# Load buffering for the row-wise infinity norm rebuilt as one shared ring, with a new tail schedule and in-ring partial maxima

A Trainium2 kernel in Tile, reviewed for correctness before it was run.

## The reference

~~~python
import numpy as np
def setup_inputs():
    rows = 8192
    cols = 8192
    return {
        "x": np.random.randn(rows, cols).astype(np.float32),
    }
def reference(
    x: np.ndarray,
) -> np.ndarray:
    return np.linalg.norm(x, ord=np.inf, axis=1)
import numpy as _np_drawn
_drawn = setup_inputs
def setup_inputs():
    _np_drawn.random.seed(21931611)
    return _drawn()
~~~

## The kernel before

This version passed the check below.

~~~python
import copy
import logging
logging.getLogger("concourse").setLevel(logging.ERROR)
from contextlib import ExitStack
import concourse.bass as bass
import concourse.tile as tile
from concourse import bass_utils, mybir
from concourse._compat import with_exitstack
F32 = mybir.dt.float32
X = mybir.AxisListType.X
TAIL = [
    [12672, 3712],
    [4992, 11392],
    [7040, 9344],
    [9344, 7040],
    [3584, 6784, 6016],
    [3968, 4224, 4736, 3456],
    [4096, 3584, 3200, 2944, 2560],
]
LAST = (
    [(0, w) for w in (2176, 1792, 1792, 1664)]
    + [(1, w) for w in (1664, 1408, 1280, 1152, 1024, 896)]
    + [(0, 768), (1, 768)]
)
HEAD, STEP = 32, 8
def segments(loads, cols):
    out, at = [], 0
    for i, w in enumerate(loads):
        end = at + w
        while at < end:
            r = at // cols
            to = min(end, (r + 1) * cols)
            out.append((i, r, at - r * cols, to - at))
            at = to
    return out
def start_first_load_early(nc):
    sp = mybir.EngineType.SP
    first, *rest = nc.main_func.blocks
    for block in rest:
        insts = block.instructions
        for i, ins in enumerate(insts):
            if ins.engine == sp and type(ins).__name__ == "InstDMACopy":
                assert not ins.sync_info.on_wait
                moved = insts[i]
                block.instructions = insts[:i] + insts[i + 1 :]
                head = first.instructions
                at = next(k for k, h in enumerate(head) if h.engine == sp)
                first.instructions = head[:at] + [moved] + head[at:]
                return
def clear_range(nc, clear, first, last):
    instr = list(clear.instr)
    assert instr[13:15] == [clear.ant_dict["range_first"], clear.ant_dict["range_last"]]
    instr[13:15] = [first, last]
    return mybir.InstISA(
        isa_opcode=clear.isa_opcode,
        instr=instr,
        op_name=clear.op_name,
        ant_dict=clear.ant_dict | {"range_first": first, "range_last": last},
        ant_isa_is_sequencer_only=clear.ant_isa_is_sequencer_only,
        verify=clear.verify,
        name=nc.get_next_instruction_name(),
        engine=clear.engine,
        ins=[],
        outs=[],
    )
def finish_on_pool(nc):
    sp, pool = mybir.EngineType.SP, mybir.EngineType.Pool
    body, end = nc.main_func.blocks[-2:]
    last_store = [
        i
        for i in body.instructions
        if i.engine == sp and type(i).__name__ == "InstDMACopy"
    ][-1]
    lane = last_store.sync_info.on_update[0].id
    insts = end.instructions
    src = next(i for i in insts if i.engine == sp)
    assert type(src).__name__ == "InstDrain" and not src.sync_info.on_update
    at = next(k for k, i in enumerate(insts) if type(i).__name__ == "InstISA")
    drain, clear = insts[at - 1], insts[at]
    assert drain.engine == clear.engine == pool
    assert type(drain).__name__ == "InstDrain"
    assert not (drain.sync_info and drain.sync_info.on_wait)
    met = {}
    for i in body.instructions:
        for s in i.sync_info.on_wait if i.sync_info else []:
            met[s.id] = max(met.get(s.id, 0), s.wait_value)
    waits = [s for s in src.sync_info.on_wait if met.get(s.id, 0) < s.wait_value]
    last = [s for s in waits if s.id == lane]
    others = [s for s in waits if s.id != lane]
    assert len(last) == 1 and clear.ant_dict["mode"] == 1
    def wait(waits, updates):
        return mybir.InstEventSemaphore(
            name=nc.get_next_instruction_name(),
            engine=pool,
            ins=[],
            outs=[],
            sync_info=mybir.SyncInfo(on_wait=waits, on_update=updates),
        )
    lo, hi = clear.ant_dict["range_first"], clear.ant_dict["range_last"]
    tail = [wait([s], []) for s in others]
    for a, b in ((lo, lane - 1), (lane + 1, hi)):
        if a <= b:
            tail.append(clear_range(nc, clear, a, b))
    reset = mybir.SyncUpdate(
        sync_type="semaphore",
        id=lane,
        ant_name=last[0].ant_name,
        update_mode="sem-sub-imm",
        update_value=last[0].wait_value,
    )
    tail.append(wait(last, [reset]))
    end.instructions = [i for i in insts[: at - 1] if i.name != src.name] + tail
def rewait(i, waits):
    return copy.replace(
        i,
        sync_info=mybir.SyncInfo(
            on_wait=waits, on_update=list(i.sync_info.on_update)
        ),
    )
def drop_implied_waits(nc):
    sp, dve = mybir.EngineType.SP, mybir.EngineType.DVE
    body = nc.main_func.blocks[-2]
    insts = list(body.instructions)
    counter, seen, upto = None, {}, []
    for i in insts:
        if i.engine != dve or i.sync_info is None:
            continue
        for s in i.sync_info.on_wait:
            assert s.sync_type == "semaphore" and s.wait_mode == "sem-ge-imm"
            seen[s.id] = max(seen.get(s.id, 0), s.wait_value)
        for s in i.sync_info.on_update:
            assert s.update_mode in ("sem-inc", "sem-add-imm")
            assert counter in (None, s.id)
            counter = s.id
            upto += [dict(seen)] * s.update_value
    behind, total = {}, {}
    for n, i in enumerate(insts):
        if i.sync_info is None:
            continue
        waits = i.sync_info.on_wait
        own = max([s.wait_value for s in waits if s.id == counter], default=0)
        if type(i).__name__ == "InstDMACopy":
            (up,) = i.sync_info.on_update
            total[up.id] = total.get(up.id, 0) + up.update_value
            behind[up.id, total[up.id]] = own
            if i.engine == sp and own and len(waits) > 1:
                known = upto[own - 1]
                insts[n] = rewait(
                    i,
                    [
                        s
                        for s in waits
                        if s.id == counter or s.wait_value > known.get(s.id, 0)
                    ],
                )
        elif i.engine == dve and own and len(waits) > 1:
            past = max(behind.get((s.id, s.wait_value), 0) for s in waits)
            if past >= own:
                insts[n] = rewait(i, [s for s in waits if s.id != counter])
    body.instructions = insts
def clear_partials_early(nc):
    pool = mybir.EngineType.Pool
    main, (*_, body, end) = nc.main_func.blocks[0], nc.main_func.blocks
    (clear,) = [i for i in body.instructions if type(i).__name__ == "InstMemset"]
    assert clear.engine == pool and not clear.sync_info.on_wait
    (up,) = clear.sync_info.on_update
    for block in (body, end):
        block.instructions = [
            i
            if i.sync_info is None or all(s.id != up.id for s in i.sync_info.on_wait)
            else rewait(i, [s for s in i.sync_info.on_wait if s.id != up.id])
            for i in block.instructions
            if i.name != clear.name
        ]
    clear = copy.replace(clear, sync_info=mybir.SyncInfo(on_wait=[], on_update=[]))
    head = list(main.instructions)
    at = next(
        k
        for k, i in enumerate(head)
        if i.engine == pool and type(i).__name__ == "InstDrain"
    )
    main.instructions = head[:at] + [clear] + head[at:]
def open_without_vector(nc):
    dve, pool = mybir.EngineType.DVE, mybir.EngineType.Pool
    main = nc.main_func.blocks[0]
    out = []
    for i in main.instructions:
        kind = type(i).__name__
        if i.engine == dve and kind in ("InstDrain", "InstEventSemaphore"):
            continue
        if i.engine == pool and kind == "InstEventSemaphore":
            waits = [
                copy.replace(s, wait_value=s.wait_value - 1)
                for s in i.sync_info.on_wait
            ]
            updates = [
                copy.replace(s, update_value=s.update_value - 1)
                for s in i.sync_info.on_update
            ]
            assert all(s.update_value == 3 for s in updates)
            i = copy.replace(
                i, sync_info=mybir.SyncInfo(on_wait=waits, on_update=updates)
            )
        out.append(i)
    main.instructions = out
@with_exitstack
def kernel_body(
    ctx: ExitStack,
    tc: tile.TileContext,
    x: bass.AP,
    out: bass.AP,
    G: int = 4,
    B: int = 2,
    BUFS: int = 3,
    PAD: int = 256,
    LINE: int = 128,
):
    nc = tc.nc
    P = nc.NUM_PARTITIONS
    rows, cols = x.shape
    W = B * cols
    n_tail = B * (len(TAIL) + 1)
    n_bulk_rows = rows // P - n_tail
    assert n_bulk_rows % (G * B) == 0
    A = n_bulk_rows // (G * B)
    split = n_bulk_rows * P
    x_b = x[:split].rearrange("(a p n b) c -> a n p (b c)", p=P, a=A, n=G, b=B)
    out_b = out[:split].rearrange("(a p n b) -> p a (n b)", p=P, a=A, n=G, b=B)
    x_t = x[split:].rearrange("(p t b) c -> t p (b c)", p=P, b=B)
    out_t = out[split:].rearrange("(p t) -> p t", p=P)
    outp = ctx.enter_context(tc.tile_pool(name="outp", bufs=1))
    sbuf = ctx.enter_context(tc.tile_pool(name="sbuf", bufs=BUFS))
    segs = [segments(loads, cols) for loads in TAIL]
    k_max = max(sum(r == b for _, r, _, _ in s) for s in segs for b in range(B))
    parts_of = [sum(r == b for r, _ in LAST) - 1 for b in range(B)]
    assert sum(parts_of) <= PAD
    r_bulk = outp.tile([P, A, G * B], F32)
    r_tail = outp.tile([P, n_tail], F32)
    part = outp.tile([P, n_tail - B, k_max], F32)
    used = [HEAD, A * G * B, n_tail, (n_tail - B) * k_max]
    gap = -sum(-(-n // STEP) * STEP for n in used) % LINE
    outp.tile([P, gap], F32, name="gap")
    nc.gpsimd.memset(part[:], 0.0)
    def absmax(o, i):
        return nc.vector.reduce_max(
            out=o, in_=i, axis=X, apply_absolute_value=True
        )
    for a in range(A):
        for n in range(G):
            t = sbuf.tile([P, W + PAD], F32, tag="t")
            nc.sync.dma_start(out=t[:, :W], in_=x_b[a, n])
            absmax(
                r_bulk[:, a, n * B : (n + 1) * B],
                t[:, :W].rearrange("p (b c) -> p b c", b=B),
            )
    for i, loads in enumerate(TAIL):
        t = sbuf.tile([P, W + PAD], F32, tag="t")
        todo = segs[i]
        seen = [0] * B
        at = 0
        for j, w in enumerate(loads):
            nc.sync.dma_start(out=t[:, at : at + w], in_=x_t[i][:, at : at + w])
            at += w
            for _, b, c, n in [s for s in todo if s[0] == j]:
                k, lo = seen[b], b * cols + c
                absmax(part[:, i * B + b, k : k + 1], t[:, lo : lo + n])
                seen[b] += 1
    def after(ins, first, kind):
        info = mybir.DependencyInfo(kind, mybir.DependencyReason.SCHED_ONLY)
        tc.add_manual_dep(ins.ins, first.ins.name, info, reason="order")
    t = sbuf.tile([P, W + PAD], F32, tag="t")
    left = parts_of[:]
    col = [0] * B
    at, slot = 0, {}
    ends = [w for _, w in LAST[-B:]]
    lo = W - sum(ends)
    for b in range(B):
        slot[b] = -(-lo // LINE) * LINE + ends[b]
        lo = slot[b] + parts_of[b]
    assert lo <= W + PAD
    for j, (b, w) in enumerate(LAST):
        final = left[b] == 0
        to = slot[b] - w if final else at
        frm = b * cols + col[b]
        nc.sync.dma_start(out=t[:, to : to + w], in_=x_t[len(TAIL)][:, frm : frm + w])
        col[b] += w
        if final:
            r = n_tail - B + b
            absmax(r_tail[:, r : r + 1], t[:, to : slot[b] + parts_of[b]])
        else:
            left[b] -= 1
            k = slot[b] + left[b]
            done = absmax(t[:, k : k + 1], t[:, to : to + w])
            at += w
        if j == 0:
            ins = absmax(r_tail[:, : n_tail - B], part[:])
            after(ins, done, mybir.DependencyClass.NoSync)
        if j == len(LAST) - 4:
            ins = nc.scalar.dma_start(out=out_b, in_=r_bulk[:])
            after(ins, done, mybir.DependencyClass.Sync)
    nc.sync.dma_start(out=out_t, in_=r_tail[:])
    nc.at_finalize(clear_partials_early)
    nc.at_finalize(drop_implied_waits)
    nc.at_finalize(start_first_load_early)
    nc.at_finalize(finish_on_pool)
    nc.at_finalize(open_without_vector)
_INS = ['x']
_OUTS = [((8192,), 'float32')]
def kernel(**inputs):
    import numpy as _np
    import concourse.bacc as _bacc
    import concourse.tile as _tile
    from concourse import mybir as _mybir
    from concourse.bass_utils import run_bass_kernel_spmd as _run
    nc = _bacc.Bacc("TRN2", target_bir_lowering=False, num_devices=1)
    arrays, args = {}, []
    for name in _INS:
        a = _np.ascontiguousarray(inputs[name])
        if a.dtype.kind in "iu":
            a = a.astype(_np.int64)
        arrays[f"in_{name}_dram"] = a
        args.append(nc.dram_tensor(f"in_{name}_dram", a.shape, _mybir.dt.from_np(a.dtype), kind="ExternalInput").ap())
    for i, (shape, dtype) in enumerate(_OUTS):
        dt = _mybir.dt.from_np(_np.dtype(dtype))
        args.append(nc.dram_tensor(f"out_{i}_dram", shape, dt, kind="ExternalOutput").ap())
    with _tile.TileContext(nc) as tc:
        kernel_body(tc, *args)
    r = _run(nc, [arrays], core_ids=[0])
    got = tuple(r.results[0][f"out_{i}_dram"] for i in range(len(_OUTS)))
    return got[0]
~~~

## The change

The kernel computes the largest absolute value of each of 8192 rows. The change replaces three rotating load tiles with one long SBUF ring, which the bulk loads use as three fixed slots and through which a sequence of 29 mostly shrinking tail loads then runs. When a row is split over several loads, the maxima of its early pieces go into the columns just in front of its last piece, so one final reduction covers both. This removes the zeroed `part` buffer, its memset and the finalize pass that moved the memset, and lets tail loads run further ahead of VectorE.

~~~diff
--- before.py
+++ after.py
@@ -7,33 +7,15 @@
 from concourse import bass_utils, mybir
 from concourse._compat import with_exitstack
 F32 = mybir.dt.float32
 X = mybir.AxisListType.X
+HEAD, STEP = 32, 8
 TAIL = [
-    [12672, 3712],
-    [4992, 11392],
-    [7040, 9344],
-    [9344, 7040],
-    [3584, 6784, 6016],
-    [3968, 4224, 4736, 3456],
-    [4096, 3584, 3200, 2944, 2560],
+    14784, 13120, 11776, 9472, 8192, 8192, 7616, 6720,
+    6016, 4224, 4928, 4416, 3968, 3072, 3200, 2816,
+    2560, 2304, 2048, 1856, 1600, 1472, 1344, 1152,
+    1088, 960, 832, 640, 704,
 ]
-LAST = (
-    [(0, w) for w in (2176, 1792, 1792, 1664)]
-    + [(1, w) for w in (1664, 1408, 1280, 1152, 1024, 896)]
-    + [(0, 768), (1, 768)]
-)
-HEAD, STEP = 32, 8
-def segments(loads, cols):
-    out, at = [], 0
-    for i, w in enumerate(loads):
-        end = at + w
-        while at < end:
-            r = at // cols
-            to = min(end, (r + 1) * cols)
-            out.append((i, r, at - r * cols, to - at))
-            at = to
-    return out
 def start_first_load_early(nc):
     sp = mybir.EngineType.SP
     first, *rest = nc.main_func.blocks
     for block in rest:
@@ -157,30 +139,8 @@
             past = max(behind.get((s.id, s.wait_value), 0) for s in waits)
             if past >= own:
                 insts[n] = rewait(i, [s for s in waits if s.id != counter])
     body.instructions = insts
-def clear_partials_early(nc):
-    pool = mybir.EngineType.Pool
-    main, (*_, body, end) = nc.main_func.blocks[0], nc.main_func.blocks
-    (clear,) = [i for i in body.instructions if type(i).__name__ == "InstMemset"]
-    assert clear.engine == pool and not clear.sync_info.on_wait
-    (up,) = clear.sync_info.on_update
-    for block in (body, end):
-        block.instructions = [
-            i
-            if i.sync_info is None or all(s.id != up.id for s in i.sync_info.on_wait)
-            else rewait(i, [s for s in i.sync_info.on_wait if s.id != up.id])
-            for i in block.instructions
-            if i.name != clear.name
-        ]
-    clear = copy.replace(clear, sync_info=mybir.SyncInfo(on_wait=[], on_update=[]))
-    head = list(main.instructions)
-    at = next(
-        k
-        for k, i in enumerate(head)
-        if i.engine == pool and type(i).__name__ == "InstDrain"
-    )
-    main.instructions = head[:at] + [clear] + head[at:]
 def open_without_vector(nc):
     dve, pool = mybir.EngineType.DVE, mybir.EngineType.Pool
     main = nc.main_func.blocks[0]
     out = []
@@ -210,97 +170,93 @@
     x: bass.AP,
     out: bass.AP,
     G: int = 4,
     B: int = 2,
-    BUFS: int = 3,
-    PAD: int = 256,
-    LINE: int = 128,
+    SLOTS: int = 3,
+    PAD: int = 64,
 ):
     nc = tc.nc
     P = nc.NUM_PARTITIONS
     rows, cols = x.shape
     W = B * cols
-    n_tail = B * (len(TAIL) + 1)
+    R = SLOTS * W + PAD * 8
+    n_tail = sum(TAIL) // cols
+    assert sum(TAIL) == n_tail * cols
     n_bulk_rows = rows // P - n_tail
     assert n_bulk_rows % (G * B) == 0
     A = n_bulk_rows // (G * B)
     split = n_bulk_rows * P
     x_b = x[:split].rearrange("(a p n b) c -> a n p (b c)", p=P, a=A, n=G, b=B)
     out_b = out[:split].rearrange("(a p n b) -> p a (n b)", p=P, a=A, n=G, b=B)
-    x_t = x[split:].rearrange("(p t b) c -> t p (b c)", p=P, b=B)
+    x_t = x[split:].rearrange("(p t) c -> p (t c)", p=P)
     out_t = out[split:].rearrange("(p t) -> p t", p=P)
-    outp = ctx.enter_context(tc.tile_pool(name="outp", bufs=1))
-    sbuf = ctx.enter_context(tc.tile_pool(name="sbuf", bufs=BUFS))
-    segs = [segments(loads, cols) for loads in TAIL]
-    k_max = max(sum(r == b for _, r, _, _ in s) for s in segs for b in range(B))
-    parts_of = [sum(r == b for r, _ in LAST) - 1 for b in range(B)]
-    assert sum(parts_of) <= PAD
-    r_bulk = outp.tile([P, A, G * B], F32)
-    r_tail = outp.tile([P, n_tail], F32)
-    part = outp.tile([P, n_tail - B, k_max], F32)
-    used = [HEAD, A * G * B, n_tail, (n_tail - B) * k_max]
-    gap = -sum(-(-n // STEP) * STEP for n in used) % LINE
-    outp.tile([P, gap], F32, name="gap")
-    nc.gpsimd.memset(part[:], 0.0)
+    pool = ctx.enter_context(tc.tile_pool(name="sbuf", bufs=1))
+    r_bulk = pool.tile([P, A, G * B], F32)
+    r_tail = pool.tile([P, n_tail], F32)
+    used = [HEAD, A * G * B, n_tail]
+    gap = -sum(-(-n // STEP) * STEP for n in used) % PAD
+    pool.tile([P, gap], F32, name="gap")
+    ring = pool.tile([P, R], F32)
     def absmax(o, i):
         return nc.vector.reduce_max(
             out=o, in_=i, axis=X, apply_absolute_value=True
         )
-    for a in range(A):
-        for n in range(G):
-            t = sbuf.tile([P, W + PAD], F32, tag="t")
-            nc.sync.dma_start(out=t[:, :W], in_=x_b[a, n])
-            absmax(
-                r_bulk[:, a, n * B : (n + 1) * B],
-                t[:, :W].rearrange("p (b c) -> p b c", b=B),
-            )
-    for i, loads in enumerate(TAIL):
-        t = sbuf.tile([P, W + PAD], F32, tag="t")
-        todo = segs[i]
-        seen = [0] * B
-        at = 0
-        for j, w in enumerate(loads):
-            nc.sync.dma_start(out=t[:, at : at + w], in_=x_t[i][:, at : at + w])
-            at += w
-            for _, b, c, n in [s for s in todo if s[0] == j]:
-                k, lo = seen[b], b * cols + c
-                absmax(part[:, i * B + b, k : k + 1], t[:, lo : lo + n])
-                seen[b] += 1
     def after(ins, first, kind):
         info = mybir.DependencyInfo(kind, mybir.DependencyReason.SCHED_ONLY)
         tc.add_manual_dep(ins.ins, first.ins.name, info, reason="order")
-    t = sbuf.tile([P, W + PAD], F32, tag="t")
-    left = parts_of[:]
-    col = [0] * B
-    at, slot = 0, {}
-    ends = [w for _, w in LAST[-B:]]
-    lo = W - sum(ends)
-    for b in range(B):
-        slot[b] = -(-lo // LINE) * LINE + ends[b]
-        lo = slot[b] + parts_of[b]
-    assert lo <= W + PAD
-    for j, (b, w) in enumerate(LAST):
-        final = left[b] == 0
-        to = slot[b] - w if final else at
-        frm = b * cols + col[b]
-        nc.sync.dma_start(out=t[:, to : to + w], in_=x_t[len(TAIL)][:, frm : frm + w])
-        col[b] += w
-        if final:
-            r = n_tail - B + b
-            absmax(r_tail[:, r : r + 1], t[:, to : slot[b] + parts_of[b]])
-        else:
-            left[b] -= 1
-            k = slot[b] + left[b]
-            done = absmax(t[:, k : k + 1], t[:, to : to + w])
-            at += w
-        if j == 0:
-            ins = absmax(r_tail[:, : n_tail - B], part[:])
-            after(ins, done, mybir.DependencyClass.NoSync)
-        if j == len(LAST) - 4:
+    for a in range(A):
+        for n in range(G):
+            at = (a * G + n) % SLOTS * W
+            t = ring[:, at : at + W]
+            nc.sync.dma_start(out=t, in_=x_b[a, n])
+            absmax(
+                r_bulk[:, a, n * B : (n + 1) * B],
+                t.rearrange("p (b c) -> p b c", b=B),
+            )
+    pieces, at = [], 0
+    for j, w in enumerate(TAIL):
+        end = at + w
+        while at < end:
+            r = at // cols
+            to = min(end, (r + 1) * cols)
+            pieces.append((j, r, to - at))
+            at = to
+    of_row = [[k for k, s in enumerate(pieces) if s[1] == r] for r in range(n_tail)]
+    here = A * G % SLOTS * W
+    start, slot = [], []
+    for j, w in enumerate(TAIL):
+        first = next(s for s in pieces if s[0] == j)
+        ks = of_row[first[1]]
+        n_part = len(ks) - 1 if pieces[ks[-1]][0] == j else 0
+        at = -(-(here + n_part) // PAD) * PAD
+        if at + w > R:
+            at = -(-n_part // PAD) * PAD
+        start.append(at)
+        slot.append(at - n_part)
+        here = at + w
+    src = 0
+    for j, w in enumerate(TAIL):
+        at = start[j]
+        nc.sync.dma_start(out=ring[:, at : at + w], in_=x_t[:, src : src + w])
+        src += w
+        here = [k for k, s in enumerate(pieces) if s[0] == j]
+        offs = [at + sum(pieces[i][2] for i in here[:m]) for m in range(len(here))]
+        todo = list(zip(here, offs))
+        if slot[j] != at:
+            todo = todo[1:] + todo[:1]
+        for k, lo in todo:
+            _, r, n = pieces[k]
+            ks = of_row[r]
+            if k == ks[-1]:
+                frm = slot[j] if len(ks) > 1 else lo
+                done = absmax(r_tail[:, r : r + 1], ring[:, frm : lo + n])
+            else:
+                to = slot[pieces[ks[-1]][0]] + ks.index(k)
+                done = absmax(ring[:, to : to + 1], ring[:, lo : lo + n])
+        if j == len(TAIL) - 3:
             ins = nc.scalar.dma_start(out=out_b, in_=r_bulk[:])
             after(ins, done, mybir.DependencyClass.Sync)
     nc.sync.dma_start(out=out_t, in_=r_tail[:])
-    nc.at_finalize(clear_partials_early)
     nc.at_finalize(drop_implied_waits)
     nc.at_finalize(start_first_load_early)
     nc.at_finalize(finish_on_pool)
     nc.at_finalize(open_without_vector)
~~~

## The check

The check is the build for the chip, then a run in the instruction-level simulator with its race detector on. The run must end, and the outputs must be finite and agree with the reference within bounds. The ways it can end:

A. it passes
B. a data race: two accesses to the same memory (SBUF, PSUM or DRAM) that nothing orders, a PSUM bank conflict among them
C. a semaphore race: a wait that different increments can meet, or an increment or clear that is not ordered with a wait and can change what the wait sees
D. deadlock or hang: instructions wait on each other for ever, whether the build finds the cycle, the simulator stops, or the run times out
E. NaN or inf turns up in an output or on the way
F. wrong values: finite, but they differ from the reference by more than the check allows
G. a read of memory that was never written or still holds another tile's data, or an access out of bounds
H. the build refuses the kernel: no space, an operand or instruction that the hardware rules do not allow, or a check of the builder such as low-precision accumulation
I. the chip stops the program with an error

## The review, before the run

**Shapes and space.** `sum(TAIL)` is 131072 = 16 × 8192, so `n_tail` is 16, 48 bulk rows per partition remain, and `A` is 6. `R` is 3·16384 + 512 = 49664 floats, or 198,656 bytes. With `r_bulk`, `r_tail` and `gap` the total is about 199 KB, less than the old three slots alone and under the usable 208 KiB. The 24 bulk loads end on a slot boundary, so the tail starts at `here = 0`.

**Ring placement.** Working the `start`/`slot` loop through:
- Loads 0 to 3 start at 0, 14848, 28032 and 39872. Load 3 ends at 49344, inside `R`.
- Load 4 would end at 57536, so it wraps to 0. Loads 5 to 10 follow up to 46080.
- Load 11 would end at 50560, so it wraps to 64 with slot 63.
- Loads 12 to 28 run from 4480 to 36352 without wrapping.

No access leaves the tile.

**Partials.** A row begun in an earlier load is always finished by the first piece of its last load, because the loads take the tail's columns in order. `n_part` therefore covers every case.
- Row 1 goes through column 14847, row 3 through 28031 and row 4 through 39871.
- Row 11 goes through 63, and row 12 through 8510 and 8511.
- Row 14 uses 26492..26495, row 15 uses 35641..35647.

`ks.index(k)` fills exactly `len(ks) - 1` columns. `ring[:, frm : lo + n]` then reads those columns and the final piece with no hole, so it reads no unwritten byte. Rows held in one load take `frm = lo`.

**Overwrites between partial write and final read.** This place deserves the least trust, since a partial lands ahead of the load pointer, in old data.
- At load 10, column 63 still holds load 4's bytes, which VectorE reduced earlier. Load 11 then writes only from 64.
- Row 12's columns 8510 and 8511 lie between load 12 (ends 8448) and load 13 (starts 8512).
- Row 15's columns lie between load 27 (ends 35584) and load 28 (starts 35648).

No load issued in between covers a live slot. The rotation `todo[1:] + todo[:1]` only moves the finishing reduction to the end of its load, and each piece keeps its own offset.

**Ordering.** All of this is one tile, so Tile derives the overlaps. A reload waits for the VectorE reads of the bytes it replaces. Load 5 over 8192..16384, for example, must wait for the reduction reading 14847..16448. A final reduction waits on its DMA and on VectorE's own count for the partials.

**`drop_implied_waits`.** A DMA keeps its VectorE wait and loses another wait only if VectorE had met that value by that count. Load 20 may need both load 7's VectorE tick and an earlier load's semaphore. The second is not implied, so it stays. A VectorE self-wait goes only if the DMA it waits on had itself waited for that count. For load 28 the DMA's count comes from load 8, far below the tick of row 15's last partial, so the self-wait survives.

**Finalize passes.** The first bulk load has no predecessor, so `assert not ins.sync_info.on_wait` holds. `out_t` depends on every `r_tail` writer and stays the last SP DMA. The `out_b` store has only two loads and `out_t` behind it in program order, so with eight hardware DMA semaphores it should not share the last store's. Pool waits for it before the clear. No Pool work remains in the body, so removing `clear_partials_early` leaves no stale wait. The opening barrier edit does not depend on the memset.

**Other checks, found safe.**
- `x_t` as `p (t c)` is contiguous per partition, and row `p*16 + t` matches `out_t`.
- The largest tail run is 59,136 bytes.
- Each `r_tail` column is written exactly once.
- Absolute maximum in fp32 has no rounding.
- `after(ins, done, ...)` at load 26 names a real reduction.
- No deadlock: every wait points backward in program order.

The remaining doubt is overlap tracking within one heavily reused tile. The earlier version already mixed DMA and VectorE writes to subranges of one tile.

Chances: A 0.86, B 0.04, C 0.02, D 0.01, E 0.01, F 0.02, G 0.01, H 0.02, I 0.01.

Forecast: A

## The result

The version passed the check. It also gave the right result on a Trainium2 chip.

## Which parts matter

Each of these was run through the same check:

- the change without its part at lines 161 to 182 (from `def clear_partials_early(nc):`) of the kernel before: passed the check

## Why

The version passed the check and also gave the right result on the chip. The review's column numbers agree with a fresh count.

**Placement of partials.** A row split over several loads keeps its early maxima just in front of its last piece. The line is `at = -(-(here + n_part) // PAD) * PAD`, followed by `slot.append(at - n_part)`. Because `n_part` is added before rounding up, the slot never falls inside the load before it.

- For the last load, `here` is 35584 and `n_part` is 7, so `at` is 35648 and the slot is 35641..35647. Load 27 ends at 35584.
- Had the round-up used `here` alone, `at` would be 35584 and the slot 35577..35583, inside load 27. In program order that load would replace the six maxima of loads 21 to 26 with raw data. The result would be finite and probably too small (not run).
- Eleven rows have partials: 1, 3, 4, 8 to 15. In each, the columns lie between the end of one load and the start of the next, or, for row 11, in front of the wrapped load.

**The wrap.** Load 11 would end at 50560, past `R` = 49664. The line `at = -(-n_part // PAD) * PAD` puts it at 64 with slot 63. A plain `at = 0` would have left a slot of -1 (not run). Column 63 held load 4's data, which VectorE had reduced before it wrote row 11's partial.

**No holes.** `to = slot[pieces[ks[-1]][0]] + ks.index(k)` fills exactly `len(ks) - 1` columns, and `ring[:, frm : lo + n]` starts at the first. This is why the zeroed `part` could go. A wrong index would read leftovers of another row. The ring is one tile, and these columns were filled by the bulk loads, so such a slip could give finite wrong values and no NaN (not run).

**Reuse of ring bytes.** No slot is released here, since `ring`, `r_bulk` and `r_tail` are separate tiles written in place. What orders a new load against old readers is Tile's tracking of overlaps within `ring`. Load 5 (8192..16384), for example, overwrites bytes that row 1's final reduction reads at 14847..16448. The clean race detector supports that the needed waits are there.

**VectorE reading its own partials.** The Trainium skill's VectorE page reports stale reads when one Vector instruction uses what the previous one wrote with no semaphore. `drop_implied_waits` strips a self-wait only under `if past >= own`. Load 28's DMA replaces bytes of load 8, so any VectorE count it waited for is far below that of row 15's last partial. The self-wait stays. If that comparison were loosened, the final reduction could read a partial before it landed (not run).

**Finalize passes.** With the memset gone, VectorE's inputs come only from SP loads and its own writes, so removing the pass leaves no consumer behind. The asserts left in the other passes held, since the build succeeded.

**What the evidence does not settle.** The one part-removed run restores only the definition at lines 161 to 182. The line `nc.at_finalize(clear_partials_early)` stays deleted in it, so the run shows only that an uncalled function is harmless. No run isolates the ring, the rotation `todo[1:] + todo[:1]` or the waits. Which semaphore the `out_b` store received is not shown either.

## On a chip

The simulator pass may leave open timing effects, but here a right result on a Trainium2 chip is reported as well. The code replaces part of the closing semaphore clear with a `sem-sub-imm` on one semaphore, and nothing shown says whether the kernel was executed repeatedly, so the state left for a later execution is not shown.

## The review in hindsight

The forecast was right. The deciding step was working the `start`/`slot` loop with real numbers and then asking whether any load issued between a partial's write and its final read covers its columns. The numbers given for loads 0 to 11, and the slots at 63, 8510..8511 and 35641..35647, are correct. The argument that load 28's self-wait survives `drop_implied_waits` is also sound.

The coverage was thinner than the wording. "No load issued in between covers a live slot" was backed by three rows. The list of partial columns named seven of the eleven split rows. It left out row 8 at 24063, row 9 at 30847, row 10 at 36927 and row 13 at 17662..17663. All four hold for the same reason, the `here + n_part` round-up with no wrap among the row's loads. Stating that rule would have closed every row but row 11, whose last load wraps and needs its own check.

The sentence that `out_b` "should not share the last store's" semaphore was an estimate. No line in `finish_on_pool` asserts it, and the pass does not show the assignment.

## What to carry to other kernels

When rotating tiles become one hand-managed ring, tabulate start and end of every load and check each parked value against all loads between its write and its last read, the wrap included. In such a ring a hole reads old finite data, so an uninitialised-read check may stay silent and the column count has to be checked as well. When a pass strips waits, check that a Vector instruction reading a column written by an earlier Vector instruction keeps a semaphore wait, direct or implied by another wait, that covers that write, since the skill's VectorE page reports stale reads between consecutive Vector instructions without one.
